# A change to a kernel

A Trainium2 kernel in raw Bass. Each change is traced through the code before it is run; then its result is given, and at the end why.

## The inputs

From the reference program:

~~~python
D_MODEL = 2048
BATCH = 1
SEQ = 256
DEPTH = 2
N_A = DEPTH // 2
N_B = DEPTH - N_A
MEM_LEN = 256
RET_HEADS = 8
RET_DK = D_MODEL // 16
RET_DV = 2 * RET_DK
RET_CHUNK = 128
RET_THETA_BASE = 10000.0
DIL_CONFIG = ((128, 1), (512, 4), (2048, 16))
DIL_HEADS = 16
DIL_DH = D_MODEL // 16
DIL_BLOCK = 128
MEM_HEADS = 4
MEM_DH = D_MODEL // 8
EPS = 1e-6
RET_QK_W = RET_HEADS * RET_DK
RET_V_W = RET_HEADS * RET_DV
DIL_W = DIL_HEADS * DIL_DH
MEM_W = MEM_HEADS * MEM_DH
MIX_W_A = RET_V_W + MEM_W
MIX_W_B = DIL_W + MEM_W
IN_W_A = 2 * RET_QK_W + 2 * RET_V_W + 2 * MEM_W
IN_W_B = len(DIL_CONFIG) * DIL_W + DIL_W + 2 * MEM_W
KV_W = 2 * len(DIL_CONFIG) * DIL_W
GRID_W = 64
CTX_LEN = 256
N_MIXERS = 4
ROPE_BASE = 10000.0
NEG_INF = -1e30
BLOCK = 128
HEAD_DIM = 128
SWA_HEADS = D_MODEL // HEAD_DIM
SWA_KV_HEADS = SWA_HEADS // 4
SWA_WINDOW = BLOCK
SWA_WIDTH = SWA_HEADS * HEAD_DIM
SWA_IN = SWA_WIDTH + 2 * SWA_KV_HEADS * HEAD_DIM + SWA_WIDTH
MLA_Q_RANK = 512
def setup_inputs(seed=0):
    out = dict(first_inputs(seed))
    for name, value in second_inputs(seed + 1).items():
        if name != "x":
            out[name + "_2"] = value
    return out
def setup_inputs(seed=0):
    import zlib
    import numpy as np
    out = dict(_drawn_inputs(seed))
    spreads = {}
    factors = {'norm_a': 3.068,
     'norm_b': 8.0,
     'mem_norm_g': 8.0,
     'kv_norm_g': 8.0,
     'final_norm_g': 2.904,
     'ctx_2': 3.542,
     'norm_g_2': 8.0,
     'ada_b_2': 7.628,
     'swa_q_g_2': 8.0,
     'swa_k_g_2': 8.0,
     'swa_sink_2': 8.0,
     'mla_qa_g_2': 8.0,
     'mla_kva_g_2': 8.0,
     'mla_w_qb_2': 3.466,
     'mla_qn_nope_g_2': 8.0,
     'mla_qn_pe_g_2': 8.0,
     'mla_kn_nope_g_2': 8.0,
     'mla_kn_pe_g_2': 8.0}
    for name, (base, spread) in spreads.items():
        noise = np.random.default_rng([zlib.crc32(name.encode()), seed]).standard_normal(out[name].shape)
        drawn = base * np.exp(spread * noise) if base else spread * noise
        out[name] = __import__('jax').numpy.asarray(drawn.astype(out[name].dtype))
    for name, factor in factors.items():
        out[name] = (out[name] * factor).astype(out[name].dtype)
    return out
~~~

## The kernel

This version passes the check below. Parts that the changes do not touch are left out, as marked.

~~~python
import math
from contextlib import ExitStack
import numpy as np
import concourse.bass as bass
from concourse import mybir
F32 = mybir.dt.float32
F32R = mybir.dt.float32r
I32 = mybir.dt.int32
ALU = mybir.AluOpType
ACT = mybir.ActivationFunctionType
AX = mybir.AxisListType
P = 128
D = 2048
KD = D // P
SEQ = 256
TT = SEQ // P
NB = 512
EPS = 1e-6
RING = 4
CK = 2
KSTEP = CK * P
RET_HEADS, RET_DK, RET_DV = 8, 128, 256
MEM_HEADS, MEM_DH = 4, 256
MEM_W = MEM_HEADS * MEM_DH
# ... lines 25 to 28 left out
MIX_W = D + MEM_W
# ... lines 30 to 72 left out
def at(index, add=0, div=1, mul=1):
# ... lines 74 to 78 left out
def later(index, n, reg=None, stride=0):
# ... lines 80 to 84 left out
        self.halves, self.width = halves, width
# ... lines 86 to 107 left out
def build(nc, a, out):
    ctx = ExitStack()
    with ctx:
# ... lines 111 to 113 left out
        def sem(name):
            if name not in sems:
                sems[name] = ctx.enter_context(nc.semaphore(name))
            return sems[name]
# ... lines 118 to 122 left out
        proj = sb("proj", [P, 20 * NB])
# ... lines 124 to 128 left out
        small = sb("small", [P, 112])
        magic = sb("magic", [P, 16], I32)
        work = sb("work", [P, 5120])
# ... lines 132 to 137 left out
        psum = ctx.enter_context(nc.psum_tensor("psum", [P, 8, NB], F32))
        flat = psum[:, :, :].rearrange("p b n -> p (b n)")
        mix_dram = nc.dram_tensor("mix_dram", (2, SEQ, MIX_W), F32, kind="Internal").ap()
        ada_dram = nc.dram_tensor("ada_dram", (2, 2, 3 * D), F32, kind="Internal").ap()
# ... lines 142 to 228 left out
        def load_chunk(sp, p, ch, b, k, c):
            slot = ch[0] % RING
            col = p.column(b, 0 if c is None else c)
            if ch[0] >= RING:
                sp.wait_ge(lo_ready, at(ch, 1 - RING))
                if not k and not isinstance(col, int):
                    sp.sem_inc(paced, 1)
            src = p.weight[k * KSTEP:(k + 1) * KSTEP, bass.ds(col, p.width)]
            sp.dma_start(raw[:, slot, :, 0:p.width], src.rearrange("(u p) n -> p u n", p=P)).then_inc(raw_in[slot], 16)
# ... lines 238 to 269 left out
        def fill_load(sp, name, c=None):
# ... lines 271 to 282 left out
            if used[1]:
                sp.sem_inc(paced, 1)
        def fill_multiply(pe, name, c=None):
            for n in range(ABLK):
# ... lines 287 to 289 left out
                for k in range(ACH):
                    pe.wait_ge(raw_in[k % RING], at((split_at[0] + used[0] + RING + k,
                                                     split_at[1] + used[1]), RING, RING, 16))
                    for u in range(CK):
                        last = nc.tensor.matmul(psum[0:2, 2 * pair, :], condT[:, k * CK + u, :],
                                                raw[:, k % RING, u, :], start=(k == 0 and u == 0),
                                                stop=(k == ACH - 1 and u == CK - 1))
                    last.then_inc(ada_used, 1)
        def fill_take(act, name, c=None):
            for n in range(ABLK):
# ... lines 300 to 307 left out
                act.dma_start(ada_dram[layer, :, bass.ds(block * NB, NB)], astage[:, :]).then_inc(ada_stored, 16)
# ... lines 309 to 335 left out
        def multiply(pe, name, operands, c=None, prep=None):
            p = prods[name]
            if prep is not None:
                ph, src, tiles = prep
# ... lines 340 to 342 left out
            for b, ch, g, _ in p.loop(pe, turn_of(p, c), prep is not None):
                for k in range(p.chunks):
                    slot = (ch[0] + k) % RING
                    if prep is not None and isinstance(b, int) and b == 0:
                        if k:
                            prep_pe(pe, ph, src, range(min(4 + rate * (k - 1), groups), min(4 + rate * k, groups)))
                        pe.wait_ge(tiles_split, before[ph] + per_chunk * (k + 1))
                    pe.wait_ge(lo_ready, at(ch, k + 1))
                    for half in range(p.halves):
# ... lines 352 to 354 left out
                        for t in range(TT):
                            for u in range(CK):
                                passes = operands(k * CK + u, half, t)
                                for n, (left, right) in enumerate(passes):
                                    last = nc.tensor.matmul(
# ... lines 360 to 362 left out
                        if k == p.chunks - 1 and half < p.halves - 1:
                            last.then_inc(first_half_done, 1)
                    last.then_inc(split_free, 1)
# ... lines 366 to 370 left out
        def take_copy(dst, halves=1, func=ACT.Copy):
            def take(b, ch, g, h, p):
                for half in range(halves):
# ... lines 374 to 376 left out
                    parts, tiles, width = to.shape[0], to.shape[1], to.shape[2]
# ... lines 378 to 401 left out
        def rsqrt(x, n):
            dve, y, h, t = nc.vector, small[:, 64:64 + n], small[:, 80:80 + n], small[:, 96:96 + n]
            x = x[:, 0:n]
            dve.tensor_scalar(x, x, EPS, None, ALU.add)
            dve.drain()
            dve.tensor_scalar(y.bitcast(I32), x.bitcast(I32), 1, None, ALU.logical_shift_right)
            dve.tensor_scalar(h, x, 0.5, None, ALU.mult)
            dve.drain()
            dve.tensor_tensor(y.bitcast(I32), magic[:, 0:n], y.bitcast(I32), ALU.subtract)
            dve.drain()
            steps = 3
            for n in range(steps):
                dve.tensor_tensor(t, y, y, ALU.mult)
                dve.drain()
                dve.tensor_tensor(t, t, h, ALU.mult)
                dve.drain()
                dve.scalar_tensor_tensor(out=y, in0=t, scalar=1.5, in1=y, op0=ALU.subtract, op1=ALU.mult)
                dve.drain()
            dve.tensor_scalar(x, y, (-1.0) ** steps, None, ALU.mult)
            dve.drain()
        def row_scale(src, scr, tiles, width):
            dve = nc.vector
            for t in range(tiles):
                dve.tensor_tensor_reduce(scr(t), src(t), src(t), 1.0 / width, 0.0, ALU.mult, ALU.add,
                                         small[:, t:t + 1])
            dve.drain()
            rsqrt(small[:, 0:tiles], tiles)
# ... lines 429 to 463 left out
        def rotate(lo, hi, cos, sin, shape, scr):
# ... lines 465 to 470 left out
            for to, x, w in ((t[0], lo, cos), (t[1], hi, sin), (t[2], lo, sin), (t[3], hi, cos)):
                dve.tensor_tensor(to, x, w, ALU.mult)
            dve.drain()
            dve.tensor_tensor(lo, t[0], t[1], ALU.subtract)
            dve.tensor_tensor(hi, t[2], t[3], ALU.add)
            dve.drain()
        rows_ready, tiles_turned = sem("rows_ready"), sem("tiles_turned")
        tiles_hi, tiles_split = sem("tiles_hi"), sem("tiles_split")
        preps = (("memn0", KD), ("xn0", KD), ("mixa", MIX_W // P), ("memn1", KD), ("xn1", KD), ("kvn", KD),
                 ("mixb", MIX_W // P), ("swa", 2 * KD), ("mixs", 2 * KD), ("mla", 2 * KD), ("cqn", 4), ("ckvn0", 2), ("ckvn1", 2), ("mixm", KD))
# ... lines 481 to 487 stand in the diff
            for g in groups:
                if g == 0:
                    pe.wait_ge(rows_ready, rows_of(ph))
                if before[ph] + g >= 4:
                    pe.wait_ge(tiles_split, before[ph] + g - 3)
                for kk in range(2):
                    for t in range(TT):
                        cols = slice(kk * SEQ + t * P, kk * SEQ + (t + 1) * P)
                        last = nc.tensor.transpose(psum[:, 4 + (before[ph] + g) % 4, cols], src(t, 2 * g + kk),
                                                   ident[:, :])
                last.then_inc(tiles_turned, 1)
# ... lines 499 to 501 left out
        def prep_act(act, ph, kt, hi, gain, shift=None):
            for g in range(kt // 2):
                act.wait_ge(tiles_turned, before[ph] + g + 1)
                for kk in range(2):
                    k = 2 * g + kk
                    tile = psum[:, 4 + (before[ph] + g) % 4, kk * SEQ:(kk + 1) * SEQ]
                    scale = 1.0 if gain is None else gain(k)
# ... lines 509 to 511 left out
                    last = nc.scalar.activation(hi(k), tile, ACT.Identity, scale=scale, bias=bias)
                last.then_inc(tiles_hi, 1)
        def prep_dve(dve, ph, kt, hi, lo, gain, shift=None):
            for g in range(kt // 2):
                dve.wait_ge(tiles_hi, before[ph] + g + 1)
                for kk in range(2):
                    k = 2 * g + kk
                    tile = psum[:, 4 + (before[ph] + g) % 4, kk * SEQ:(kk + 1) * SEQ]
                    if shift is not None:
                        last = dve.tensor_tensor(lo(k), shifted_scr(ph, g, kk), hi(k).bitcast(F32), ALU.subtract)
                    elif gain is not None:
                        last = dve.scalar_tensor_tensor(out=lo(k), in0=tile, scalar=gain(k),
                                                        in1=hi(k).bitcast(F32), op0=ALU.mult, op1=ALU.subtract)
                    else:
                        last = dve.tensor_tensor(lo(k), tile, hi(k).bitcast(F32), ALU.subtract)
# ... lines 527 to 539 stand in the diff
                if n >= 4:
                    pe.wait_ge(sem(f"{ph}_tcopied"), at(index, n - 3))
                col = 0
                for src in sources:
                    d = src.shape[1]
                    last = nc.tensor.transpose(psum[0:d, bank, col:col + P], src, ident[:, :])
                    col += P
                last.then_inc(sem(f"{ph}_tturned"), 1)
        def turn_act(act, ph, groups, index=(0, [])):
            for n, (sources, dst) in enumerate(groups):
                act.wait_ge(sem(f"{ph}_tturned"), at(index, n + 1))
                d = sources[0].shape[1]
                nc.scalar.activation(dst, psum[0:d, 4 + n % 4, 0:len(sources) * P], ACT.Copy)\
                    .then_inc(sem(f"{ph}_tcopied"), 1)
        def att_pe(pe, ph, units, probs, probsT, index=(0, [])):
            def scores(n):
                for left, right, col, start, stop in units[n]["qk"]:
                    width = right.shape[1]
                    base = 2 * NB * (n % 2) + col
                    last = nc.tensor.matmul(flat[:, base:base + width], left, right, start=start, stop=stop)
                last.then_inc(sem(f"{ph}_scores"), 1)
            scores(0)
            scores(1)
            for n, unit in enumerate(units):
                keys = len(unit["v"])
                pe.wait_ge(sem(f"{ph}_probs"), at(index, n + 1))
                for j in range(keys):
                    last = nc.tensor.transpose(flat[:, 4 * NB + j * P:4 * NB + (j + 1) * P],
                                               probs[n % 2][:, j * P:(j + 1) * P], ident[:, :])
                last.then_inc(sem(f"{ph}_probsT"), 1)
                if n + 2 < len(units):
                    scores(n + 2)
                pe.wait_ge(sem(f"{ph}_pcopied"), at(index, n + 1))
                if n >= 2:
                    pe.wait_ge(sem(f"{ph}_taken"), at(index, n - 1))
                for j, v in enumerate(unit["v"]):
                    last = nc.tensor.matmul(psum[:, 6 + n % 2, 0:v.shape[1]], probsT[:, j * P:(j + 1) * P], v,
                                            start=(j == 0), stop=(j == keys - 1))
                last.then_inc(sem(f"{ph}_output"), 1)
            pe.wait_ge(sem(f"{ph}_taken"), at(index, len(units)))
        def att_act(act, ph, units, probs, probsT, masked, index=(0, [])):
            def exps(n):
                unit = units[n]
                width = len(unit["v"]) * P
                act.wait_ge(sem(f"{ph}_bias"), at(index, n + 1))
                bias = small[:, 34 + n % 2:35 + n % 2]
                src = flat[:, 2 * NB * (n % 2):2 * NB * (n % 2) + width] if unit["mask"] is None \
                    else masked[n % 2][:, 0:width]
                last = nc.scalar.activation(probs[n % 2][:, 0:width], src, ACT.Exp, bias=bias, scale=unit["scale"],
                                            accum_out=small[:, 36 + n % 4:37 + n % 4])
                if unit["sink"] is not None:
                    last = nc.scalar.activation(small[:, 56 + n % 4:57 + n % 4], unit["sink"], ACT.Exp, bias=bias)
                last.then_inc(sem(f"{ph}_probs"), 1)
            exps(0)
            for n, unit in enumerate(units):
                if n + 1 < len(units):
                    exps(n + 1)
                width = len(unit["v"]) * P
                act.wait_ge(sem(f"{ph}_probsT"), at(index, n + 1))
                nc.scalar.activation(probsT[:, 0:width], flat[:, 4 * NB:4 * NB + width], ACT.Copy)\
                    .then_inc(sem(f"{ph}_pcopied"), 1)
        def att_dve(dve, ph, units, masked, index=(0, []), between=()):
            def bias(n):
                unit = units[n]
                width = len(unit["v"]) * P
                top = small[:, 32 + n % 2:33 + n % 2]
                dve.wait_ge(sem(f"{ph}_scores"), at(index, n + 1))
                src = flat[:, 2 * NB * (n % 2):2 * NB * (n % 2) + width]
# ... lines 608 to 616 left out
                if unit["sink"] is None:
                    last = dve.tensor_scalar(neg, top, -unit["scale"], None, ALU.mult)
                else:
                    last = dve.tensor_scalar(neg, top, -unit["scale"], unit["nsink"], ALU.mult, ALU.min)
                last.then_inc(sem(f"{ph}_bias"), 1)
            def finish(n):
# ... lines 623 to 625 left out
                dve.wait_ge(sem(f"{ph}_output"), at(index, n + 1))
# ... lines 627 to 634 left out
                dve.scalar_tensor_tensor(out=unit["out"], in0=psum[:, 6 + n % 2, 0:dv], scalar=inv, in1=unit["gate"],
                                         op0=ALU.mult, op1=ALU.mult).then_inc(sem(f"{ph}_taken"), 1)
# ... lines 637 to 645 left out
        def unit(qk, v, scale, gate, to, mask=None, sink=None, nsink=None):
            return {"qk": qk, "v": v, "scale": scale, "gate": gate, "out": to, "mask": mask, "sink": sink,
# ... lines 648 to 651 left out
        side3 = side[:, :].rearrange("p (t n) -> p t n", t=TT)
        p_rows = [proj[:, t * D:(t + 1) * D] for t in range(4)]
# ... lines 654 to 660 stand in the diff
                mem_turns.append(([x[:, t, h * MEM_DH + d * P:h * MEM_DH + (d + 1) * P] for d in range(2)
                                   for t in range(TT)], xT[:, h].rearrange("p d n -> p (d n)")))
        mem_units = [unit([(mem_qT[:, h, d, t * P:(t + 1) * P], mem_kT[:, h, d, :], 0, d == 0, d == 1)
                           for d in range(2)],
                          [side3[:, j, MEM_W + h * MEM_DH:MEM_W + (h + 1) * MEM_DH] for j in range(TT)],
                          MEM_DH ** -0.5, mem_qg[:, t, MEM_W + h * MEM_DH:MEM_W + (h + 1) * MEM_DH],
                          mem_out[:, t, h * MEM_DH:(h + 1) * MEM_DH])
                     for h in range(MEM_HEADS) for t in range(TT)]
        RW = 6 * NB
        RH = 4
        ret_x = proj[:, 0:TT * RW].rearrange("p (t n) -> p t n", t=TT)
        ret_qT = proj[:, 6144:7168].rearrange("p (h n) -> p h n", h=RH)
        ret_kT = proj[:, 7168:8192].rearrange("p (h n) -> p h n", h=RH)
        ret_out = proj[:, 8192:10240].rearrange("p (t n) -> p t n", t=TT)
# ... lines 675 to 708 left out
        ST = 2 * TT
# ... lines 710 to 721 left out
        def swa_units(c):
            units = []
            for h in range(4):
                for t in range(ST):
                    keys = slice(0, 2 * SEQ) if t < TT else slice(SEQ, 2 * SEQ)
                    tiles = range(ST) if t < TT else range(TT, ST)
# ... lines 728 to 788 left out
        def cut(rows):
            return lambda t, k: rows(t)[:, k * P:(k + 1) * P]
# ... lines 791 to 795 left out
        x_row = lambda t: xres[:, t, :]
        s_row = lambda t: side3[:, t, :]
        n_row = lambda t: p_rows[t]
        n_row2 = lambda t: p_rows[2 + t]
        mix_x = proj[:, 0:TT * MIX_W].rearrange("p (t n) -> p t n", t=TT)
        gates = [proj[:, 0:D], proj[:, D:2 * D]]
# ... lines 802 to 808 stand in the diff
            def turn(names, c, follow, follow_c=None):
                for n, name in enumerate(names):
# ... lines 811 to 818 left out
            for n, (turns, names, _) in enumerate(phases):
                follow = phases[n + 1][1][0] if n + 1 < len(phases) else None
                follow_c = 0 if follow is not None and phases[n + 1][0] > 1 else None
                if turns == 1:
                    turn(names, None, follow, follow_c)
# ... lines 824 to 831 left out
        def _(pool):
            token_rows = lambda ap: ap.rearrange("(t p) n -> p t n", p=P)
            pool.dma_start(ident[:, :], a["t_ident"]).then_inc(sem("consts_in"), 16)
            for name, row, n in GAINS:
                src = a[name]
                if len(src.shape) == 2:
                    src = src.rearrange("a n -> (a n)")
                pool.dma_start(grow[row:row + n // P, :], src.rearrange("(k p) -> k p", p=P))\
# ... lines 840 to 842 left out
            pool.dma_start(side3[:, :, :], token_rows(a["mem"][0])).then_inc(sem("mem_in"), 16)
            pool.dma_start(xres[:, :, :], token_rows(a["x"][0])).then_inc(sem("x_in"), 16)
            pool.wait_ge(sem("gains_turned"), 1)
            def store(ph, count, src, row, col, width):
                pool.wait_ge(sem(f"{ph}_taken"), count)
                dst = mix_dram[row, :, bass.ds(col, width)]
                pool.dma_start(token_rows(dst), src).then_inc(sem(f"{ph}_stored"), 16)
            def mix_in(ph, stores, tiles):
                for name, count in stores:
# ... lines 852 to 865 stand in the diff
            with pool.Fori(0, 4) as c:
                store("dil", c * 8 + 8, dil_out[:, :, :], 0, c * NB, NB)
            mix_in("mixb", (("mem1", 1), ("dil", 4)), [(0, mix_x, MIX_W)])
            pool.dma_start(side3[:, :, :], token_rows(a["ctx_2"][0])).then_inc(sem("ctx_in"), 16)
            pool.wait_ge(tiles_split, split_of("mixb", MIX_W // P))
            pool.dma_start(fgain, a["final_norm_g"].unsqueeze(0).partition_broadcast(P)).then_inc(sem("fgain_in"), 16)
            def ada_in(layer):
                pool.wait_ge(ada_stored, 16 * ada_blocks[layer])
                src = ada_dram[layer].rearrange("v (k p) -> v k p", p=P)
                for v in range(2):
                    pool.dma_start(arow[32 * v:32 * v + 32, :], src[v, 0:32, :]).then_inc(sem("arow_in"), 16)
# ... lines 877 to 887 left out
            pool.wait_ge(tiles_split, split_of("swa", 2 * KD))
            row = lambda ap, n: ap.unsqueeze(0).partition_broadcast(P) if len(ap.shape) == 1 else ap
            for dst, src in ((wk(2560, 1024), a["t_swa"]), (wk(3584, 256), a["t_swar"]),
                             (swa_gain[0], row(a["swa_q_g_2"][0], P)), (swa_gain[1], row(a["swa_k_g_2"][0], P)),
                             (swa_sink, row(a["swa_sink_2"][0], P))):
                pool.dma_start(dst, src).then_inc(sem("swa_tables"), 16)
# ... lines 894 to 900 left out
            pool.wait_ge(tiles_split, split_of("mixs", 2 * KD))
            gates_in(0, 2)
            ada_in(1)
            pool.wait_ge(tiles_split, split_of("mla", 2 * KD))
            for dst, src in ((mla_gqn, row(a["mla_qn_nope_g_2"][0], P)), (mla_gqp, row(a["mla_qn_pe_g_2"][0], P)),
                             (mla_gkn, row(a["mla_kn_nope_g_2"][0], P)), (mla_gkp, row(a["mla_kn_pe_g_2"][0], P)),
                             (wk(4480, 128), a["t_mlar"])):
                pool.dma_start(dst, src).then_inc(sem("mla_tables"), 16)
# ... lines 909 to 911 left out
            pool.dma_start(token_rows(out[0]), xres[:, :, :]).then_inc(sem("out_stored"), 16)
            pool.wait_ge(sem("out_stored"), 16)
        @block.scalar
        def _(act):
            def blocks_in(dst, halves=1):
                return take_copy(dst, halves)
            def silu_in(dst, halves=1):
                return take_copy(dst, halves, ACT.Silu)
            def settled(ph):
                act.drain().then_inc(sem(f"{ph}_blocks"), 1)
            cols_of = lambda x3, add=0: (lambda b, half: x3[:, 2 * half:2 * half + TT, bass.ds(b * NB + add, NB)])
            act.wait_ge(sem("turned0"), 1)
            nc.scalar.activation(gcols[:, :], psum[:, 4, 0:GROWS], ACT.Copy).then_inc(sem("gains_turned"), 1)
            nc.scalar.activation(condT[:, :, :], psum[:, 5, 0:32].rearrange("p (v k) -> p k v", v=2), ACT.Silu)\
                .then_inc(sem("cond_ready"), 1)
            act.wait_ge(sem("gains_turned"), 1)
            for n in range(RING):
# ... lines 929 to 936 stand in the diff
                ph = f"mem{layer}"
                settled(ph)
                fill_take(act, f"memg{layer}")
                turn_act(act, ph, mem_turns)
# ... lines 941 to 947 stand in the diff
                        split(act, round_hi, "ret_g", silu_in(cols_of(ret_x, 4 * NB)), c)
                        settled("ret")
                        fill_take(act, "ret_g", c)
                        turn_act(act, "ret", ret_turns, (0, [(c, 4)]))
                        settled("ret")
                        for n in range(8):
                            act.wait_ge(sem("ret_output"), at((n, [(c, 8)]), 1))
                            nc.scalar.activation(ret_scr[:, 0:RET_DV], psum[:, 6 + n % 2, 0:RET_DV], ACT.Square,
                                                 accum_out=small[:, 48 + n:49 + n])
# ... lines 957 to 962 stand in the diff
                        split(act, round_hi, "dil_q", blocks_in(cols_of(dil_x, 6 * NB)), c)
                        split(act, round_hi, "dil_g", silu_in(cols_of(dil_x, 9 * NB)), c)
# ... lines 965 to 971 left out
                mix = "mixa" if layer == 0 else "mixb"
                prep_act(act, mix, MIX_W // P, mix_of(ahi, bhi), None)
# ... lines 974 to 979 stand in the diff
            settled("swak")
            turn_act(act, "swak", swa_kturns)
            settled("swak")
            with act.Fori(0, 4) as c:
# ... lines 984 to 987 left out
                settled("swa")
                fill_take(act, "swa_g", c)
                turn_act(act, "swa", swa_qturns, (0, [(c, 4)]))
                settled("swa")
# ... lines 992 to 997 stand in the diff
            split(act, round_hi, "mla_kv", blocks_in(lambda b, half: mla_ckv[:, 2 * half:2 * half + TT, :], 2))
            settled("mlal")
# ... lines 1000 to 1006 left out
            for c in range(2):
                split(act, round_hi, "mla_kvb", blocks_in(cols_of(lat), 2), c)
                settled("mla")
                for pair in range(4):
                    turn_act(act, "mla", mla_turns(c, pair), (16 * c + 4 * pair, []))
                    settled("mla")
                    att_act(act, "mla", mla_units(c, pair), mla_probs, mla_probsT, None, (16 * c + 4 * pair, []))
# ... lines 1014 to 1016 left out
        def _(dve):
            dve.memset(magic[:, :], 0x5F3759DF)
            for n in range(RING):
# ... lines 1020 to 1031 stand in the diff
                ph = f"mem{layer}"
# ... lines 1033 to 1039 stand in the diff
                        dve.wait_ge(sem("ret_blocks"), c * 2 + 1)
                        for t in range(TT):
                            x = ret_x[:, t, 0:2 * NB].rearrange("p (h s n) -> p h s n", h=2 * RH, s=2)
                            cs, sn = (w[:, t].unsqueeze(1).to_broadcast([P, 2 * RH, RET_DK // 2])
                                      for w in (ret_cos, ret_sin))
                            rotate(x[:, :, 0], x[:, :, 1], cs, sn, [P, 2 * RH, RET_DK // 2], ret_scr)
                        dve.drain().then_inc(sem("ret_rotated"), 1)
                        def decayed(h):
                            dve.wait_ge(sem("ret_scores"), at((h, [(c, RH)]), 1))
                            s = ret_s[h % 2]
                            dec = ret_decay[:, bass.ds(c * RH + h, 1)].rearrange("p a n -> p (a n)")
                            dve.tensor_tensor(s[:, 0:SEQ], psum[:, h % 2, 0:SEQ], dec, ALU.mult)
                            dve.tensor_tensor(s[:, SEQ:SEQ + P], psum[:, h % 2, SEQ:SEQ + P], dec[:, 0:P], ALU.mult)\
                                .then_inc(sem("ret_decayed"), 1)
                        def gated(n):
                            h, t = n // TT, n % TT
                            cols = slice(h * RET_DV, (h + 1) * RET_DV)
                            dve.wait_ge(sem("ret_square"), at((n, [(c, 8)]), 1))
# ... lines 1058 to 1064 stand in the diff
                                decayed(h + 1)
                            gated(2 * h)
                            gated(2 * h + 1)
                        dve.drain()
                        ss = small[:, 48:56]
                        dve.tensor_scalar(ss, ss, 1.0 / RET_DV, None, ALU.mult)
                        dve.drain()
                        rsqrt(ss, 8)
                        for t in range(TT):
                            o = ret_out[:, t, :].rearrange("p (h n) -> p h n", h=RH)
# ... lines 1075 to 1085 stand in the diff
                        split(dve, rest_lo, "dil_kv", None, c)
                        split(dve, rest_lo, "dil_q", None, c)
                        split(dve, rest_lo, "dil_g", None, c)
                        for pair in range(2):
# ... lines 1090 to 1100 stand in the diff
                dve.scalar_tensor_tensor(out=x_row(t), in0=x_row(t), scalar=small[:, t:t + 1], in1=fgain,
                                         op0=ALU.mult, op1=ALU.mult)
            dve.drain()
            def modulation(layer):
# ... lines 1105 to 1107 left out
                for v in range(2):
                    dve.tensor_tensor(acols[:, v, :], acols[:, v, :], psum[:, 4, 64:96], ALU.add)
                dve.drain()
                for v in range(2):
                    dve.scalar_tensor_tensor(out=acols[:, v, 16:32], in0=acols[:, v, 16:32], scalar=1.0,
                                             in1=gcols[:, 64 + 16 * layer:80 + 16 * layer], op0=ALU.add,
# ... lines 1114 to 1121 stand in the diff
                for v in range(n):
                    dve.tensor_tensor(gates[v], gates[v], proj[:, n * D:(n + 1) * D], ALU.add)
                dve.drain()
            modulation(0)
            dve.wait_ge(sem("ctx_in"), 16)
            modulated("swa")
# ... lines 1128 to 1142 left out
            dve.sem_inc(sem("swa_free"), 1)
            with dve.Fori(0, 4) as c:
# ... lines 1145 to 1148 left out
                for n, sign in enumerate((1.0, -1.0)):
                    dve.tensor_scalar(swa_sinks[:, 4 * n:4 * n + 4], swa_sink[:, bass.ds(c * 4, 4)], sign, None,
                                      ALU.mult)
                dve.drain().then_inc(sem("swa_rows"), 1)
                att_dve(dve, "swa", swa_units(c), swa_masked, (0, [(c, 16)]))
# ... lines 1154 to 1164 stand in the diff
                split(dve, rest_lo, name)
            dve.wait_ge(sem("mlal_blocks"), 1)
            dve.wait_ge(sem("mla_tables"), 80)
            for ph, src, tiles, width in (("cqn", lambda t: mla_cq[:, t], TT, MLA_QR),
                                          ("ckvn0", lambda t: mla_ckv[:, t, 0:MLA_KVR], TT, MLA_KVR),
                                          ("ckvn1", lambda t: mla_ckv[:, TT + t, 0:MLA_KVR], TT, MLA_KVR)):
# ... lines 1171 to 1177 stand in the diff
                     mla_scr)
            dve.drain().then_inc(sem("mlap_rows"), 1)
# ... lines 1180 to 1185 left out
            def pair_norm(c, pair):
                h = 8 * c + 2 * pair
                pieces, col, start = [], 8, 0
# ... lines 1189 to 1221 left out
            for c in range(2):
# ... lines 1223 to 1226 left out
                for pair in range(4):
                    steps = pair_norm(c, pair + 1) if pair < 3 else ()
# ... lines 1229 to 1235 stand in the diff
            dve.drain().then_inc(sem("x_done"), 1)
        @block.tensor
        def _(pe):
            for free in bank_free:
                pe.sem_inc(free, 1)
# ... lines 1241 to 1245 left out
            for layer in range(2):
                multiply(pe, f"memkv{layer}", of_a, prep=(f"memn{layer}", cut(n_row), KD))
                multiply(pe, f"memq{layer}", of_a, prep=(f"xn{layer}", cut(n_row), KD))
# ... lines 1249 to 1255 left out
                if layer == 0:
                    with pe.Fori(0, 2) as c:
# ... lines 1258 to 1269 left out
                        for h in range(RH):
                            if h + 1 < RH:
                                products(h + 1)
                            pe.wait_ge(sem("ret_decayed"), at((h, [(c, RH)]), 1))
                            s = ret_s[h % 2]
                            v = [ret_x[:, j, 2 * NB + h * RET_DV:2 * NB + (h + 1) * RET_DV] for j in range(TT)]
                            for t in range(TT):
# ... lines 1277 to 1280 left out
                                last = nc.tensor.matmul(o, s[:, t * P:(t + 1) * P], v[0], start=True, stop=t == 0)
                                if t:
                                    last = nc.tensor.matmul(o, s[:, SEQ:SEQ + P], v[1], start=False, stop=True)
                                last.then_inc(sem("ret_output"), 1)
                else:
                    prep_pe(pe, "kvn", cut(n_row), range(KD // 2))
                    prepared(pe, "kvn", KD)
                    with pe.Fori(0, 4) as c:
# ... lines 1289 to 1293 left out
                        for pair in range(2):
                            turn_pe(pe, "dil", dil_turns(pair), (6 * pair, [(c, 12)]))
                            pe.wait_ge(sem("dil_blocks"), at((pair, [(c, 3)]), 2))
# ... lines 1297 to 1303 stand in the diff
                pe.wait_ge(sem("ada_ready"), layer + 1)
            modulated(0)
            multiply(pe, "swa_kv", of_ab, prep=("swa", cut_both, 2 * KD))
# ... lines 1307 to 1309 left out
            with pe.Fori(0, 4) as c:
# ... lines 1311 to 1314 left out
                turn_pe(pe, "swa", swa_qturns, (0, [(c, 4)]))
                pe.wait_ge(sem("swa_blocks"), c * 2 + 2)
                att_pe(pe, "swa", swa_units(c), swa_probs, swa_probsT, (0, [(c, 16)]))
# ... lines 1318 to 1355 left out
~~~

## The check

Each version is built for the chip and then run in the instruction-level simulator with its race detector on. The run must end, and the outputs must be finite and agree with the reference within bounds. A version can fail by a data race, a semaphore race, a deadlock, NaN or inf, wrong values, a read of memory that it has not written, or a refusal by the build. The simulator fills memory that was never written with NaN and refuses most reads of bytes that still belong to an earlier tile. The race detector takes semaphore waits and drains, with what follows from them, as order. Queue order serves between TensorE's matmuls and transposes, except in the row-tile case below; on another engine it does not order a compute instruction's write after an earlier compute instruction's read, whatever the distance. It also counts as data races, when nothing orders them, two engines on one PSUM bank and 32-partition quadrant, reads included; two matmuls from different row tiles of one tiling mode into one bank and quadrant; and two Pool instructions in which different Q7 cores both read or both write the same 16 partitions, the cores being counted from each operand's start partition. A wait on an engine's compute instruction covers its earlier compute instructions. Most reads of SBUF or PSUM bytes last written under another tensor's name are refused, padding included.

## Change 1, to the kernel above

~~~diff
--- before.py
+++ after.py
@@ -481,7 +481,7 @@
         order = {ph: n for n, (ph, kt) in enumerate(preps)}
         before = {ph: sum(k // 2 for _, k in preps[:n]) for n, (ph, kt) in enumerate(preps)}
         def rows_of(ph):
-            return order[ph] + 1
+            return 2 * (order[ph] + 1)
         def split_of(ph, kt):
             return before[ph] + kt // 2
         def prep_pe(pe, ph, src, groups):
@@ -527,13 +527,28 @@
                 last.then_inc(tiles_split, 1)
         def prepared(pe, ph, kt):
             pe.wait_ge(tiles_split, split_of(ph, kt))
-        def norm_rows(dve, src, dst, tiles=TT, width=D, ready=True):
-            row_scale(src, dst, tiles, width)
-            for t in range(tiles):
-                dve.tensor_scalar(dst(t), src(t), small[:, t:t + 1], None, ALU.mult)
-            last = dve.drain()
-            if ready:
-                last.then_inc(rows_ready, 1)
+        norms = ("memn0", "xn0", "memn1", "xn1", "kvn", "swa", "mla")
+        def norm_dve(dve, ph, pieces):
+            n = len(pieces)
+            for i, (src, dst) in enumerate(pieces):
+                dve.tensor_tensor_reduce(dst, src, src, 1.0 / D, 0.0, ALU.mult, ALU.add, small[:, i:i + 1])
+            dve.wait_ge(sem("norm_sums"), norms.index(ph) + 1)
+            dve.tensor_scalar(small[:, n:2 * n], small[:, n:2 * n], 1.0 / D, None, ALU.mult)
+            dve.drain()
+            rsqrt(small[:, 0:2 * n], 2 * n)
+            dve.sem_inc(sem("norm_scales"), 1)
+            for i, (src, dst) in enumerate(pieces):
+                dve.tensor_scalar(dst, src, small[:, i:i + 1], None, ALU.mult)
+            dve.drain().then_inc(rows_ready, 1)
+        def norm_act(act, ph, pieces):
+            n = len(pieces)
+            for i, (src, dst) in enumerate(pieces):
+                nc.scalar.activation(dst, src, ACT.Square, accum_out=small[:, n + i:n + i + 1])
+            act.drain().then_inc(sem("norm_sums"), 1)
+            act.wait_ge(sem("norm_scales"), norms.index(ph) + 1)
+            for i, (src, dst) in enumerate(pieces):
+                nc.scalar.activation(dst, src, ACT.Identity, scale=small[:, n + i:n + i + 1])
+            act.drain().then_inc(rows_ready, 1)
         def turn_pe(pe, ph, groups, index=(0, [])):
             for n, (sources, dst) in enumerate(groups):
                 bank = 4 + n % 4
@@ -654,7 +669,7 @@
         mem_qg = proj[:, 0:2 * D].rearrange("p (t n) -> p t n", t=TT)
         mem_qT = proj[:, 4096:6144].rearrange("p (h d n) -> p h d n", h=MEM_HEADS, d=2)
         mem_kT = proj[:, 6144:8192].rearrange("p (h d n) -> p h d n", h=MEM_HEADS, d=2)
-        mem_out = mem_qg[:, :, 0:MEM_W]
+        mem_out = side3[:, :, 0:MEM_W]
         mem_turns = []
         for h in range(MEM_HEADS):
             for x, xT in ((mem_qg, mem_qT), (side3, mem_kT)):
@@ -802,7 +817,14 @@
         grow = work[0:GROWS, 0:P]
         crow = work[0:32, 128:256]
         arow = work[0:96, 384:512]
-        fgain = proj[:, 3 * D:4 * D]
+        fgain = proj[:, 4 * D:5 * D]
+        def cut_mixa(t, k):
+            turn = RH * RET_DV // P
+            if k < turn:
+                return side3[:, t, MEM_W + k * P:MEM_W + (k + 1) * P]
+            if k < 2 * turn:
+                return ret_out[:, t, (k - turn) * P:(k - turn + 1) * P]
+            return side3[:, t, k * P - D:(k + 1) * P - D]
         block = ctx.enter_context(nc.Block())
         @block.sync
         def _(sp):
@@ -852,14 +874,11 @@
                     pool.wait_ge(sem(f"{name}_stored"), 16 * count)
                 for row, dst, width in tiles:
                     pool.dma_start(dst, token_rows(mix_dram[row, :, 0:width])).then_inc(sem(f"{ph}_in"), 16)
-            store("mem0", 8, mem_out, 0, D, MEM_W)
             pool.dma_start(wk(0, 2048), a["t_decay"]).then_inc(sem("ret_tables"), 16)
             pool.dma_start(wk(2048, 256), a["t_ret"]).then_inc(sem("ret_tables"), 16)
-            with pool.Fori(0, 2) as c:
-                pool.wait_ge(sem("ret_normed"), c + 1)
-                pool.dma_start(token_rows(mix_dram[0, :, bass.ds(c * 1024, 1024)]), ret_out[:, :, :])\
-                    .then_inc(sem("ret_stored"), 16)
-            mix_in("mixa", (("mem0", 1), ("ret", 2)), [(0, mix_x, MIX_W)])
+            pool.wait_ge(sem("ret_normed"), 1)
+            pool.dma_start(side3[:, :, MEM_W:D], ret_out[:, :, :]).then_inc(sem("ret_free"), 16)
+            pool.wait_ge(tiles_split, split_of("mixa", MIX_W // P))
             pool.dma_start(side3[:, :, :], token_rows(a["mem"][0])).then_inc(sem("mem_in"), 16)
             store("mem1", 8, mem_out, 0, D, MEM_W)
             pool.dma_start(wk(3840, 1152), a["t_dil"]).then_inc(sem("dil_tables"), 16)
@@ -929,8 +948,15 @@
                 round_hi(act, (n, []), (n, []))
             probs, probsT = two(0, 768), wk(1536, 768)
             for layer in range(2):
+                act.wait_ge(sem("mem_in"), 16 * (layer + 1))
+                norm_act(act, f"memn{layer}", [(s_row(1), n_row(1))])
                 prep_act(act, f"memn{layer}", KD, tile_of(ahi), gain_cols(0))
                 split(act, round_hi, f"memkv{layer}", blocks_in(cols_of(side3)))
+                if layer == 0:
+                    act.wait_ge(sem("x_in"), 16)
+                else:
+                    act.wait_ge(sem("x_summed"), 1)
+                norm_act(act, f"xn{layer}", [(x_row(1), n_row(1))])
                 prep_act(act, f"xn{layer}", KD, tile_of(ahi), gain_cols(16 + 16 * layer))
                 split(act, round_hi, f"memq{layer}", blocks_in(cols_of(mem_qg)))
                 split(act, round_hi, f"memg{layer}", silu_in(cols_of(mem_qg, MEM_W)))
@@ -941,7 +967,7 @@
                 settled(ph)
                 att_act(act, ph, mem_units, probs, probsT, None)
                 if layer == 0:
-                    act.wait_ge(sem("mem0_stored"), 16)
+                    act.wait_ge(sem("mem0_taken"), 8)
                     with act.Fori(0, 2) as c:
                         split(act, round_hi, "ret_qk", blocks_in(cols_of(ret_x)), c)
                         split(act, round_hi, "ret_v", blocks_in(cols_of(ret_x, 2 * NB)), c)
@@ -957,6 +983,7 @@
                             act.drain().then_inc(sem("ret_square"), 1)
                 else:
                     act.wait_ge(sem("mem1_stored"), 16)
+                    norm_act(act, "kvn", [(x_row(1), n_row(1))])
                     prep_act(act, "kvn", KD, tile_of(bhi), gain_cols(48))
                     with act.Fori(0, 4) as c:
                         split(act, round_hi, "dil_kv", blocks_in(cols_of(dil_x)), c)
@@ -974,6 +1001,8 @@
                 split(act, round_hi, "out_a" if layer == 0 else "out_b")
             def modulated(ph):
                 prep_act(act, ph, 2 * KD, both_of(ahi, bhi), ada_scale, ada_shift)
+            act.wait_ge(sem("ctx_in"), 16)
+            norm_act(act, "swa", [(s_row(t), n_row2(t)) for t in range(TT)])
             act.wait_ge(sem("ada_ready"), 1)
             modulated("swa")
             split(act, round_hi, "swa_kv", blocks_in(cols_of(swa_kv), 2))
@@ -992,6 +1021,8 @@
                 att_act(act, "swa", swa_units(c), swa_probs, swa_probsT, swa_masked, (0, [(c, 16)]))
             prep_act(act, "mixs", 2 * KD, both_of(ahi, bhi), None)
             split(act, round_hi, "out_s")
+            act.wait_ge(sem("x_summed"), 3)
+            norm_act(act, "mla", [(s_row(t), n_row2(t)) for t in range(TT)])
             act.wait_ge(sem("ada_ready"), 2)
             modulated("mla")
             split(act, round_hi, "mla_q", blocks_in(lambda b, half: mla_cq))
@@ -1020,12 +1051,12 @@
                 rest_lo(dve, (n, []), (n, []))
             for layer in range(2):
                 dve.wait_ge(sem("mem_in"), 16 * (layer + 1))
-                norm_rows(dve, s_row, n_row)
+                norm_dve(dve, f"memn{layer}", [(s_row(0), n_row(0))])
                 prep_dve(dve, f"memn{layer}", KD, tile_of(ahi), tile_of(alo), gain_cols(0))
                 split(dve, rest_lo, f"memkv{layer}")
                 if layer == 0:
                     dve.wait_ge(sem("x_in"), 16)
-                norm_rows(dve, x_row, n_row)
+                norm_dve(dve, f"xn{layer}", [(x_row(0), n_row(0))])
                 prep_dve(dve, f"xn{layer}", KD, tile_of(ahi), tile_of(alo), gain_cols(16 + 16 * layer))
                 split(dve, rest_lo, f"memq{layer}")
                 split(dve, rest_lo, f"memg{layer}")
@@ -1033,7 +1064,7 @@
                 att_dve(dve, ph, mem_units, None)
                 if layer == 0:
                     dve.wait_ge(sem("ret_tables"), 32)
-                    dve.sem_inc(sem("ret_free"), 1)
+                    dve.sem_inc(sem("ret_free"), 16)
                     with dve.Fori(0, 2) as c:
                         for name in ("ret_qk", "ret_v", "ret_g"):
                             split(dve, rest_lo, name, None, c)
@@ -1058,7 +1089,7 @@
                             dve.tensor_tensor(ret_out[:, t, cols], psum[:, 6 + n % 2, 0:RET_DV],
                                               ret_x[:, t, 4 * NB + h * RET_DV:4 * NB + (h + 1) * RET_DV],
                                               ALU.mult).then_inc(sem("ret_taken"), 1)
-                        dve.wait_ge(sem("ret_free"), c + 1)
+                        dve.wait_ge(sem("ret_free"), c * 16 + 16)
                         decayed(0)
                         for h in range(RH):
                             if h + 1 < RH:
@@ -1075,11 +1106,9 @@
                             last = dve.tensor_tensor(o, o, small[:, 48 + t:56:TT].unsqueeze(2)
                                                      .to_broadcast([P, RH, RET_DV]), ALU.mult)
                         dve.drain().then_inc(sem("ret_normed"), 1)
-                        dve.wait_ge(sem("ret_stored"), c * 16 + 16)
-                        dve.sem_inc(sem("ret_free"), 1)
                 else:
                     dve.wait_ge(sem("mem1_stored"), 16)
-                    norm_rows(dve, x_row, n_row)
+                    norm_dve(dve, "kvn", [(x_row(0), n_row(0))])
                     prep_dve(dve, "kvn", KD, tile_of(bhi), tile_of(blo), gain_cols(48))
                     dve.wait_ge(sem("dil_tables"), 16)
                     with dve.Fori(0, 4) as c:
@@ -1090,11 +1119,12 @@
                             att_dve(dve, "dil", dil_units(pair), dil_masked, (4 * pair, [(c, 8)]))
                         dve.wait_ge(sem("dil_stored"), c * 16 + 16)
                 mix = "mixa" if layer == 0 else "mixb"
-                dve.wait_ge(sem(f"{mix}_in"), 16)
-                dve.sem_inc(rows_ready, 1)
+                if layer == 1:
+                    dve.wait_ge(sem("mixb_in"), 16)
+                dve.sem_inc(rows_ready, 2)
                 prep_dve(dve, mix, MIX_W // P, mix_of(ahi, bhi), mix_of(alo, blo), None)
                 split(dve, rest_lo, "out_a" if layer == 0 else "out_b", take_add([xres]))
-                dve.drain()
+                dve.drain().then_inc(sem("x_summed"), 1)
             dve.wait_ge(sem("fgain_in"), 16)
             row_scale(x_row, n_row, TT, D)
             for t in range(TT):
@@ -1114,8 +1144,7 @@
                                              op1=ALU.mult)
                 dve.drain().then_inc(sem("ada_ready"), 1)
             def modulated(ph):
-                norm_rows(dve, x_row, n_row, ready=False)
-                norm_rows(dve, s_row, n_row2)
+                norm_dve(dve, ph, [(x_row(t), n_row(t)) for t in range(TT)])
                 prep_dve(dve, ph, 2 * KD, both_of(ahi, bhi), both_of(alo, blo), ada_scale, ada_shift)
             def add_gates(arrived, n):
                 dve.wait_ge(sem("gates_in"), 16 * arrived)
@@ -1154,11 +1183,11 @@
                 dve.wait_ge(sem("swa_stored"), c * 32 + 32)
                 dve.sem_inc(sem("swa_free"), 1)
             dve.wait_ge(sem("mixs_in"), 32)
-            dve.sem_inc(rows_ready, 1)
+            dve.sem_inc(rows_ready, 2)
             prep_dve(dve, "mixs", 2 * KD, both_of(ahi, bhi), both_of(alo, blo), None)
             add_gates(3, 2)
             split(dve, rest_lo, "out_s", take_add([xres, side3], gates))
-            dve.drain()
+            dve.drain().then_inc(sem("x_summed"), 1)
             modulation(1)
             modulated("mla")
             for name in ("mla_q", "mla_kv", "mla_g"):
@@ -1171,7 +1200,7 @@
                 row_scale(src, lambda t: mla_scr[:, t * MLA_QR:t * MLA_QR + width], tiles, width)
                 for t in range(tiles):
                     dve.tensor_scalar(src(t), src(t), small[:, t:t + 1], None, ALU.mult)
-                dve.drain().then_inc(rows_ready, 1)
+                dve.drain().then_inc(rows_ready, 2)
             head_norm([mla_ckv[:, :, MLA_KVR:MLA_KVR + MLA_ROPE]], MLA_ROPE, mla_gkp, mla_scr)
             for t in range(TT):
                 rope(mla_ckv[:, t, MLA_KVR:MLA_KVR + MLA_ROPE].unsqueeze(1), 1, t, MLA_ROPE // 2, mla_cos, mla_sin,
@@ -1229,7 +1258,7 @@
                     for step in steps[:1]:
                         step()
                     att_dve(dve, "mla", mla_units(c, pair), None, (16 * c + 4 * pair, []), steps[1:])
-            dve.sem_inc(rows_ready, 1)
+            dve.sem_inc(rows_ready, 2)
             prep_dve(dve, "mixm", KD, tile_of(ahi), tile_of(alo), None)
             add_gates(5, 1)
             split_last(dve, rest_lo, "out_m", take_add([xres], gates))
@@ -1297,7 +1326,7 @@
                             att_pe(pe, "dil", dil_units(pair), dil_probs, dil_probsT, (4 * pair, [(c, 8)]))
                 mix = "mixa" if layer == 0 else "mixb"
                 multiply(pe, "out_a" if layer == 0 else "out_b", of_mix,
-                         prep=(mix, cut(lambda t: mix_x[:, t]), MIX_W // P))
+                         prep=(mix, cut_mixa if layer == 0 else cut(lambda t: mix_x[:, t]), MIX_W // P))
             def modulated(layer):
                 pe.wait_ge(sem("arow_in"), 48 * (layer + 1))
                 nc.tensor.transpose(psum[:, 4, 0:96], arow, ident[0:96, 0:96]).then_inc(sem("ada_turned"), 1)
~~~

### Trace

1. The hunks in the diff's order.
 - `rows_of`: the count doubles, semaphore `rows_ready`.
 - `norm_rows` becomes `norm_dve`/`norm_act`: `small` columns 0 to 2n, new `norm_sums` and `norm_scales`.
 - `mem_out` moves from `mem_qg` (proj) to `side3[:, :, 0:MEM_W]`.
 - `fgain` moves to proj 8192..10240; `cut_mixa` is new.
 - Pool: `store("mem0", ...)`, the `ret_stored` loop and `mix_in("mixa")` go; an SBUF copy of `ret_out` into `side3` and a `tiles_split` wait arrive.
 - ACT: `norm_act` calls, waits on `mem_in`, `x_in`, `x_summed`, `ctx_in`, `mem0_taken`.
 - DVE: `norm_dve` calls, `ret_free` in units of 16, `rows_ready` increments of 2, `x_summed`.
 - PE: `cut_mixa` as the source for mixa.

2. `rows_ready`. For memn0 the wait is 2, and each of DVE and ACT adds 1 after a drain. Could DVE's xn0 increment stand in for ACT's memn0 one? DVE first runs `prep_dve(memn0)`, which waits `tiles_hi`; ACT raises that only after its own memn0 increment. mixa has order 2, so the wait is 6: 4 earlier plus `sem_inc(rows_ready, 2)`. swa has order 7, so 16, and ACT's early swa increment follows `prep_act(mixb)`, past the wait of 14. cqn, ckvn0 and ckvn1 each add 2. The counts agree.

3. `norm_dve` with n = 1: column 0 is DVE's sum, column 1 is ACT's. ACT's `act.drain().then_inc(norm_sums)` precedes DVE's `tensor_scalar` on column 1. `rsqrt` ends in `dve.drain()` before `sem_inc(norm_scales)`, and ACT waits `norms.index(ph) + 1` (1 for memn0, 7 for mla). With n = 2 ACT writes columns 2 and 3 early in swa, while DVE's final `row_scale` uses 0 and 1. These are disjoint, and `magic` has 16 columns for 4. Square then Identity on one `dst` has a drain between. No fault here.

4. x and proj ordering for the ACT halves. xn1 waits `x_summed` 1, raised by the drain after out_a; mla waits 3 (out_a, out_b, out_s). The early swa norm writes proj 4096..8192; the moved `fgain` at 8192..10240 is outside it, and `mix_x` reads end with the `tiles_turned` waits of `prep_act(mixb)`. This closes.

5. `cut_mixa`: `turn` = 4*256/128 = 8. k = 0 reads side3 1024..1152, k = 7 ends at 2048; k = 8 reads `ret_out` column 0; k = 16 reads side3 0..128; k = 23 reads 896..1024. This matches the old order: ret at c*1024, mem at D. The writer of side3 1024..2048 is the Pool copy, shape [128, 2, 1024] on both sides.

6. `ret_free`. DVE adds 16, and the c = 0 wait is 16. Pool waits `ret_normed` 1, then its DMA adds 16. The c = 1 wait of 32 needs both, so `ret_out` is copied before it is overwritten, and the copy has landed before mixa's `rows_ready`. Can the DMA's increments meet the c = 0 wait? They start only after `ret_normed`, which follows that wait on DVE. The skill's DMA page asks that a DMA semaphore be dedicated and 0 at first DMA use. This one stands at 16 and is shared; the printed lines do not show whether the build objects, while the counts themselves are ordered.

7. `mem_out` in side3 0..1024 overwrites the keys. DVE writes it after `mem0_output`; PE turned every key tile in `turn_pe` before attention, and a wait on PE covers its earlier instructions. ACT's `mem0_taken` 8 replaces `mem0_stored` 16 before it writes `ret_x`; at 8 the gates in `mem_qg` are read. This is sound.

8. The removed Pool block took waits with it. The helper is `def store(ph, count, ...): pool.wait_ge(sem(f"{ph}_taken"), count)`, so `store("mem0", 8, ...)` held the Pool queue until `mem0_taken` was 8, that is, until all 4*2 = 8 memory attention units of layer 0 were finished. The next lines, unchanged, are `pool.dma_start(wk(0, 2048), a["t_decay"])` and `pool.dma_start(wk(2048, 256), a["t_ret"])`. Who now holds those two DMAs? Above them in Pool's order come the two helper definitions, which issue nothing there, the `gains_turned` wait of 1, and the mem and x loads, which Pool does not await. The new `pool.wait_ge(sem("ret_normed"), 1)` comes after them. So both table loads are issued once the gains are turned, near the start of the kernel.

9. Is that region in use then? ACT sets `probs, probsT = two(0, 768), wk(1536, 768)` and passes them to `att_act(act, ph, mem_units, probs, probsT, None)`. `probsT` is wk columns 1536..2304: it overlaps t_decay in 1536..2048 and t_ret in 2048..2304. A unit has 2 value tiles, so width = 256 and `probsT[:, 0:256]` is wk 1536..1792, inside t_decay's 0..2048. The definitions of `wk` and `two` are left out; by its arguments `two(0, 768)` takes 0..1536 as two buffers, also inside t_decay. The `probsT` overlap needs only that `wk(start, width)` means one place for one argument.

10. Does anything order these writes against the DMA? In layer 0 ACT writes `probsT` after `mem0_probsT`, which PE raises after `mem0_probs`, after DVE's `mem0_bias`. None of that chain waits on `ret_tables`. Its only printed wait is DVE's `dve.wait_ge(sem("ret_tables"), 32)`, placed after `att_dve(dve, ph, mem_units, None)`. In the other direction Pool waits only on `gains_turned`, which ACT raises before memory attention. So ACT's copy into wk 1536..1792, PE's read of it, and the DMA write there are unordered. For unit 0, a middle unit and unit 7 the answer is the same. The data also suffers: whenever the DMA lands first, attention overwrites the decay table that `decayed` later multiplies by.

11. Could `gains_turned` be enough? It closes the `grow` and `crow` use of work, which is why the early point clears those readers, but it says nothing of `probs`. The suspicion stands and no printed line closes it.

12. Weighing: the counters, the split norms and the new source map hold. The missing `mem0_taken` wait before the t_decay load leaves SBUF bytes written by a DMA and by ACT without order on every schedule, so the race detector should speak before the wrong decay values reach an output. The shared `ret_free` is a small second risk. The forecast is a data race.

Verdict before the run: it fails with a data race (chance of passing: 3 in 100).

### Result

The version failed with a data race.

~~~text
RaceCondition: Single-core race (core 0)
WRITE(work) without proper synchronization with prior op WRITE(work) that updates ret_tables to 16, but this WRITE only waited on ret_tables >= 0. The prior op is SDMA packets on SWDGE queue 0 (qPoolDynamic) engines 0,1,2,3,4,5,6,7,8,9,10,11,12,13,14,15 (#12 on engine 0).
Prior Instruction I-2579 :  PL DMACopy wait:S[gains_turned]>=1 out=[dt.float32@work_set:[[5120, 128], [1, 2048]]] in=[dt.float32@in_t_decay_set:[[2048, 128], [1, 2048]]] queue=qPoolDynamic mode=Copy oob_is_err=True cce_op=AluOpType.bypass single_packet=False ant_dge_precooked=False  update:S[ret_tables]+=16
Current Instruction I-2991 : ACT Activation wait:S[mem0_bias]>=1 out=[dt.float32@work_set:[[5120, 128], [1, 256]], dt.float32@small_set+36:[[112, 128], [1, 1]]] in=[dt.float32@psum_set:[[4096, 128], [1, 256]], dt.float32@small_set+34:[[112, 128], [1, 1]], 0.0625, 0] func=ActivationFunctionType.Exp  update:S[mem0_probs]++1
~~~

## Trying a fix

Steps 8 to 10 found this. I-2579 is the t_decay load, held only by `gains_turned`; I-2991 is ACT's layer 0 `Exp` into `probs`. The repair must restore the lost order before both table loads: `mem0_taken` at 8, without the removed store.

~~~diff
--- before.py
+++ after.py
@@ -875,4 +875,5 @@
                 for row, dst, width in tiles:
                     pool.dma_start(dst, token_rows(mix_dram[row, :, 0:width])).then_inc(sem(f"{ph}_in"), 16)
+            pool.wait_ge(sem("mem0_taken"), 8)
             pool.dma_start(wk(0, 2048), a["t_decay"]).then_inc(sem("ret_tables"), 16)
             pool.dma_start(wk(2048, 256), a["t_ret"]).then_inc(sem("ret_tables"), 16)
~~~

Eight `mem0_taken` increments follow every layer 0 exponential, `probsT` copy and PE read, so both loads land after those uses of `work`. DVE raises them before it waits on `ret_tables`, so no cycle arises. What remains is a fault hidden so far: `ret_free` is shared by DVE and a DMA, and the early ACT norms rest partly on left-out lines. The counts traced for both agree, which makes a pass the likelier result. Chance of passing: 77 in 100.

The patched version stopped with an error in the simulator.

~~~text
RuntimeError: Attempt to update semaphore #124 ret_free in software dma but it must start at 0 and instead its value is 16
~~~

### A second try, on top of the first

The first fault is gone: the run got past the race on `work`, and another fault that it hid shows. It is the risk named in step 6. The message says that a software DMA tried to update `ret_free` while it stood at 16, though it must start at 0. Before the loop DVE runs `dve.sem_inc(sem("ret_free"), 16)`, and Pool's copy of `ret_out` into `side3` then adds 16 to the same semaphore. Its starting value breaks the rule, though the counts are ordered. The change gave the DMA that semaphore. A repair has to give the copy a semaphore of its own and still hold round 1 until it lands. Pool can await `ret_stored`, free again, and pass the news on as `ret_free` 2. The other printed DMA semaphores get no engine increment.

~~~diff
--- before.py
+++ after.py
@@ -879,5 +879,7 @@
             pool.dma_start(wk(2048, 256), a["t_ret"]).then_inc(sem("ret_tables"), 16)
             pool.wait_ge(sem("ret_normed"), 1)
-            pool.dma_start(side3[:, :, MEM_W:D], ret_out[:, :, :]).then_inc(sem("ret_free"), 16)
+            pool.dma_start(side3[:, :, MEM_W:D], ret_out[:, :, :]).then_inc(sem("ret_stored"), 16)
+            pool.wait_ge(sem("ret_stored"), 16)
+            pool.sem_inc(sem("ret_free"), 1)
             pool.wait_ge(tiles_split, split_of("mixa", MIX_W // P))
             pool.dma_start(side3[:, :, :], token_rows(a["mem"][0])).then_inc(sem("mem_in"), 16)
@@ -1066,5 +1068,5 @@
                 if layer == 0:
                     dve.wait_ge(sem("ret_tables"), 32)
-                    dve.sem_inc(sem("ret_free"), 16)
+                    dve.sem_inc(sem("ret_free"), 1)
                     with dve.Fori(0, 2) as c:
                         for name in ("ret_qk", "ret_v", "ret_g"):
@@ -1091,5 +1093,5 @@
                                               ret_x[:, t, 4 * NB + h * RET_DV:4 * NB + (h + 1) * RET_DV],
                                               ALU.mult).then_inc(sem("ret_taken"), 1)
-                        dve.wait_ge(sem("ret_free"), c * 16 + 16)
+                        dve.wait_ge(sem("ret_free"), c + 1)
                         decayed(0)
                         for h in range(RH):
~~~

`ret_stored` starts at 0 and has only the copy. DVE's wait of 1 in round 0 is met by its own increment; Pool's comes after `ret_normed`, hence after that wait. Round 1 waits for 2, which follows the landed copy, so `ret_out` and `side3` are safe and no cycle forms. The run stopped before layer 1, so the later ACT norms are still untested, resting partly on left-out lines. Their traced order favours a pass. Chance of passing: 80 in 100.

The patched version passed the check.

The pass confirms both edits: the table loads wait for the last memory unit, and the copy counts on its own `ret_stored`. It does not test the hunks one by one, and the patched version was not run on a chip. The patch cures both faults and gives up the early table loads and the copy's direct release of DVE. DVE could instead wait for `ret_stored` at `c * 16`; that form was not run.

## Why change 1 failed

Two accesses of the same bytes from different queues, at least one of them a write, need a semaphore wait or a drain between them, or what follows from these; the check takes nothing else as order there. Before the change, `store("mem0", 8, mem_out, 0, D, MEM_W)` supplied that order for the table loads, though its purpose was to protect the store's own source.

The second fault has another rule: a semaphore that a software DMA updates must be 0 at the DMA's first use. The simulator enforces it, and the Trainium skill's page "DMA: Bandwidth & Descriptors" states it too. Correct counts and ordered waits do not satisfy it. Before the change `ret_free` had increments from DVE alone in the printed lines, and the DMAs counted on `ret_stored`.

A chip could give wrong results: the engines synchronize only through semaphores, so attention can overwrite the decay table that `decayed` multiplies by, or the load can overwrite probabilities (not run).

The trace in hindsight. The forecast was right. Steps 8 to 10 decided it, and they hold. Step 9 leaned on `probsT` and inferred the place of `probs` from left-out `two`; the message shows the write of the Exp at the start of `work`, which settles where the first buffer starts. The `probsT` overlap in columns 1536 to 1791 is a further pair that the message does not name. Step 6 quoted the rule that decided the second fault but left open whether it would be enforced, and step 12 weighed it as a small risk. The build accepted the shared `ret_free`; the simulator refused it once the race was gone. The patched version keeps the DMA on `ret_stored` and lets DVE and Pool each add 1 to `ret_free`.

To carry over. When a call is removed, list the waits inside its helper and check which later, unchanged instructions on that queue relied on them for a buffer whose bytes another phase still uses. Give a software DMA a semaphore that is 0 at its first use.
